# A change to a kernel

A Trainium2 kernel in Tile for eight cores. Each change is traced through the code before it is run; then its result is given, and at the end why.

## The reference

~~~python
import jax, jax.numpy as jnp
from jax import lax
import numpy as np
D_MODEL = 1024
BATCH = 1
SEQ = 256
DEPTH = 1
CHUNK = 64
MIX_W = D_MODEL
POOL_W = MIX_W // 2
CONV_W = MIX_W - POOL_W
POOL_WINDOWS = (2, 4, 8, 16)
N_POOL_GROUPS = len(POOL_WINDOWS)
POOL_GROUP_W = POOL_W // N_POOL_GROUPS
N_CONV_GROUPS = 4
CONV_K = 3
IN_PROJ_W = POOL_W + 3 * CONV_W
MEM_LEN = 256
N_XHEADS = 4
XHEAD_DIM = D_MODEL // N_XHEADS
N_EXPERTS = 32
TOP_K = 4
D_FF = D_MODEL
SWIGLU_LIMIT = 7.0
SWIGLU_ALPHA = 1.702
EXPERT_BLOCK = 256
RMS_EPS = 1e-5
kernel_name = "hybrid_pool_conv_xattn_moe_encoder"
def rmsnorm(x, g):
    xf = x.astype(jnp.float32)
    y = xf * lax.rsqrt(jnp.mean(xf * xf, axis=-1, keepdims=True) + RMS_EPS)
    return (y * g.astype(jnp.float32)).astype(x.dtype)
def pool_mixer(u, w_pool, pool_scale):
    b, s, _ = u.shape
    ug = u.reshape(b, s, N_POOL_GROUPS, POOL_GROUP_W)
    cs = jnp.cumsum(ug.astype(jnp.float32), axis=1)
    pos = jnp.arange(1, s + 1, dtype=jnp.float32)
    outs = []
    for g, w in enumerate(POOL_WINDOWS):
        c = cs[:, :, g]
        prev = jnp.pad(c, ((0, 0), (w, 0), (0, 0)))[:, :s]
        cnt = jnp.minimum(pos, float(w))[None, :, None]
        outs.append((c - prev) / cnt - ug[:, :, g].astype(jnp.float32))
    d = jnp.stack(outs, axis=2).astype(u.dtype)
    y = jnp.einsum('bsgc,gcd->bsgd', d, w_pool).reshape(b, s, POOL_W)
    return y * pool_scale
def gated_short_conv(gb, gc, v, conv_w):
    z = gc * v
    rhs = conv_w[:, None, :]
    zc = lax.conv_general_dilated(z, rhs, window_strides=(1,), padding=[(CONV_K - 1, 0)],
                                  dimension_numbers=('NWC', 'WIO', 'NWC'),
                                  feature_group_count=CONV_W)
    return gb * zc
def mem_cross_attention(hn, mn, w_q, w_k, w_v, w_o):
    b, s, _ = hn.shape
    m = mn.shape[1]
    q = (hn @ w_q).reshape(b, s, N_XHEADS, XHEAD_DIM)
    k = (mn @ w_k).reshape(b, m, N_XHEADS, XHEAD_DIM)
    v = (mn @ w_v).reshape(b, m, N_XHEADS, XHEAD_DIM)
    sc = jnp.einsum('bshd,bmhd->bhsm', q, k).astype(jnp.float32) * (XHEAD_DIM ** -0.5)
    p = jax.nn.softmax(sc, axis=-1).astype(v.dtype)
    o = jnp.einsum('bhsm,bmhd->bshd', p, v).reshape(b, s, D_MODEL)
    return o @ w_o
def routed_experts(hn, w_router, b_router, w_gate_up, b_gate_up, w_down, b_down):
    b, s, d = hn.shape
    t = b * s
    xt = hn.reshape(t, d)
    logits = xt.astype(jnp.float32) @ w_router.astype(jnp.float32) + b_router.astype(jnp.float32)
    top_val, top_idx = lax.top_k(logits, TOP_K)
    gates = jax.nn.softmax(top_val, axis=-1)
    a = t * TOP_K
    flat_e = top_idx.reshape(a).astype(jnp.int32)
    flat_tok = jnp.repeat(jnp.arange(t, dtype=jnp.int32), TOP_K)
    flat_gate = gates.reshape(a)
    order = jnp.argsort(flat_e)
    sorted_e = flat_e[order]
    counts = jnp.bincount(flat_e, length=N_EXPERTS).astype(jnp.int32)
    starts = jnp.cumsum(counts) - counts
    padded = ((counts + EXPERT_BLOCK - 1) // EXPERT_BLOCK) * EXPERT_BLOCK
    pstarts = jnp.cumsum(padded) - padded
    rank = jnp.arange(a, dtype=jnp.int32) - starts[sorted_e]
    dest = pstarts[sorted_e] + rank
    p_len = a + N_EXPERTS * EXPERT_BLOCK
    n_blocks = p_len // EXPERT_BLOCK
    tok_buf = jnp.zeros((p_len,), jnp.int32).at[dest].set(flat_tok[order])
    gate_buf = jnp.zeros((p_len,), jnp.float32).at[dest].set(flat_gate[order])
    block_start = jnp.arange(n_blocks, dtype=jnp.int32) * EXPERT_BLOCK
    block_e = jnp.clip(jnp.searchsorted(pstarts, block_start, side='right') - 1, 0, N_EXPERTS - 1).astype(jnp.int32)
    def block_step(acc, blk):
        tok, g, e = blk
        xb = xt[tok]
        gu = xb @ w_gate_up[e] + b_gate_up[e]
        x_glu = jnp.minimum(gu[:, :D_FF], SWIGLU_LIMIT)
        x_lin = jnp.clip(gu[:, D_FF:], -SWIGLU_LIMIT, SWIGLU_LIMIT)
        act = (x_lin + 1) * (x_glu * jax.nn.sigmoid(SWIGLU_ALPHA * x_glu))
        y = act @ w_down[e] + b_down[e]
        acc = acc.at[tok].add((y.astype(jnp.float32) * g[:, None]).astype(acc.dtype))
        return acc, None
    acc, _ = lax.scan(block_step, jnp.zeros_like(xt),
                      (tok_buf.reshape(n_blocks, EXPERT_BLOCK),
                       gate_buf.reshape(n_blocks, EXPERT_BLOCK), block_e))
    return acc.reshape(b, s, d)
def setup_float32(seed: int = 0) -> dict:
    key = jax.random.key(0)
    ks = jax.random.split(key, 24)
    f32 = jnp.float32
    nrm = lambda k, shape, scale: jax.random.normal(k, shape, f32) * scale
    gain = lambda k, shape: 1.0 + 0.05 * jax.random.normal(k, shape, f32)
    L = DEPTH
    return {
        "x": jax.random.normal(ks[0], (BATCH, SEQ, D_MODEL), f32),
        "mem": jax.random.normal(ks[1], (BATCH, MEM_LEN, D_MODEL), f32),
        "g_mix": gain(ks[2], (L, D_MODEL)),
        "w_in": nrm(ks[3], (L, D_MODEL, IN_PROJ_W), D_MODEL ** -0.5),
        "w_pool": nrm(ks[4], (L, N_POOL_GROUPS, POOL_GROUP_W, POOL_GROUP_W), POOL_GROUP_W ** -0.5),
        "pool_scale": 1.0 + 0.1 * jax.random.normal(ks[5], (L, POOL_W), f32),
        "conv_w": nrm(ks[6], (L, CONV_K, CONV_W), CONV_K ** -0.5),
        "w_out": nrm(ks[7], (L, MIX_W, D_MODEL), MIX_W ** -0.5),
        "g_xattn": gain(ks[8], (L, D_MODEL)),
        "g_mem": gain(ks[9], (L, D_MODEL)),
        "w_q": nrm(ks[10], (L, D_MODEL, D_MODEL), D_MODEL ** -0.5),
        "w_k": nrm(ks[11], (L, D_MODEL, D_MODEL), D_MODEL ** -0.5),
        "w_v": nrm(ks[12], (L, D_MODEL, D_MODEL), D_MODEL ** -0.5),
        "w_o": nrm(ks[13], (L, D_MODEL, D_MODEL), D_MODEL ** -0.5),
        "g_moe": gain(ks[14], (L, D_MODEL)),
        "w_router": nrm(ks[15], (L, D_MODEL, N_EXPERTS), D_MODEL ** -0.5),
        "b_router": nrm(ks[16], (L, N_EXPERTS), 0.01),
        "w_gate_up": nrm(ks[17], (L, N_EXPERTS, D_MODEL, 2 * D_FF), D_MODEL ** -0.5),
        "b_gate_up": nrm(ks[18], (L, N_EXPERTS, 2 * D_FF), 0.01),
        "w_down": nrm(ks[19], (L, N_EXPERTS, D_FF, D_MODEL), D_FF ** -0.5),
        "b_down": nrm(ks[20], (L, N_EXPERTS, D_MODEL), 0.01),
        "g_final": gain(ks[21], (D_MODEL,)),
    }
def reference_float32(x, mem, g_mix, w_in, w_pool, pool_scale, conv_w, w_out,
              g_xattn, g_mem, w_q, w_k, w_v, w_o,
              g_moe, w_router, b_router, w_gate_up, b_gate_up, w_down, b_down,
              g_final):
    h = x
    for l in range(DEPTH):
        hn = rmsnorm(h, g_mix[l])
        proj = hn @ w_in[l]
        u = proj[..., :POOL_W]
        gb = proj[..., POOL_W:POOL_W + CONV_W]
        gc = proj[..., POOL_W + CONV_W:POOL_W + 2 * CONV_W]
        v = proj[..., POOL_W + 2 * CONV_W:]
        y_pool = pool_mixer(u, w_pool[l], pool_scale[l])
        y_conv = gated_short_conv(gb, gc, v, conv_w[l])
        h = h + jnp.concatenate([y_pool, y_conv], axis=-1) @ w_out[l]
        h = h + mem_cross_attention(rmsnorm(h, g_xattn[l]), rmsnorm(mem, g_mem[l]),
                                    w_q[l], w_k[l], w_v[l], w_o[l])
        h = h + routed_experts(rmsnorm(h, g_moe[l]), w_router[l], b_router[l],
                               w_gate_up[l], b_gate_up[l], w_down[l], b_down[l])
    return rmsnorm(h, g_final)
_drawn_inputs = setup_float32
def setup_float32(seed=0):
    import zlib
    import numpy as np
    out = dict(_drawn_inputs(seed))
    spreads = {}
    factors = {'g_xattn': 3.219,
     'g_mem': 4.112,
     'b_gate_up': 35.745,
     'b_down': 40.721,
     'g_moe': 2.812,
     'b_router': 7.214}
    for name, (base, spread) in spreads.items():
        noise = np.random.default_rng([zlib.crc32(name.encode()), seed]).standard_normal(out[name].shape)
        drawn = base * np.exp(spread * noise) if base else spread * noise
        out[name] = __import__('jax').numpy.asarray(drawn.astype(out[name].dtype))
    for name, factor in factors.items():
        out[name] = (out[name] * factor).astype(out[name].dtype)
    return out
def setup_inputs():
    return {k: jnp.asarray(v).astype(jnp.bfloat16) for k, v in setup_float32(0).items()}
def reference(**inputs):
    out = reference_float32(**{k: v.astype(jnp.float32) for k, v in inputs.items()})
    return jax.tree.map(lambda v: v.astype(jnp.bfloat16), out)
~~~

## The kernel

This version passes the check below. Parts that the changes do not touch are left out, as marked.

~~~python
import concourse.bass as bass
import concourse.tile as tile
from concourse import mybir
BF = mybir.dt.bfloat16
F16 = mybir.dt.float16
F32 = mybir.dt.float32
I32 = mybir.dt.int32
ALU = mybir.AluOpType
ACTF = mybir.ActivationFunctionType
AX = mybir.AxisListType
ET = mybir.EngineType
EPS = 1e-5
CAP = 64
OV = CAP
DEPTH = 4
RING = 28
PIECES = ((0, 512), (512, 768), (768, 1024))
OUTS = tuple((c, c + 256) for c in range(0, 1024, 256))
A8 = ("core_a", "core_b", "hbm")
A4 = ("core_a", "core_b")
def input_shard_spec():
    return {
# ... lines 23 to 33 left out
def kernel(tc, ins, outs):
    nc = tc.nc
    out = outs[0]
    PE, DVE, ACT, POOL, SP = nc.tensor, nc.vector, nc.scalar, nc.gpsimd, nc.sync
    pid_sp = SP.partition_id()
    pid_v = DVE.partition_id()
    groups = [list(range(8))]
    def bc(ap, dim, n):
        a = ap.unsqueeze(dim)
        shape = list(a.shape)
        shape[dim] = n
        return a.broadcast_to(shape)
    with (
        tc.sbuf_pool(name="keep", bufs=1) as kp,
        tc.sbuf_pool(name="wk", bufs=1) as wk,
        tc.sbuf_pool(name="ring", bufs=RING) as ring,
        tc.psum_pool(name="ps", bufs=1) as ps,
        tc.manual_schedule(engines={ET.PE, ET.DVE, ET.Activation, ET.Pool}),
    ):
        def big(shape=(128, 512), dt=F32, name="big"):
            return ps.tile(list(shape), dt, name=name, tag="big", bufs=2)
        def res(shape=(128, 512), dt=F32, name="res"):
            return ps.tile(list(shape), dt, name=name, tag="res", bufs=2)
        def misc(shape=(128, 512), dt=F32, name="misc"):
            return ps.tile(list(shape), dt, name=name, tag="misc", bufs=2)
        def gu(shape=(128, 512), dt=F32, name="gu"):
            return ps.tile(list(shape), dt, name=name, tag="gu", bufs=2)
        def slot():
            return ring.tile([128, 2048], BF, name="w")
        rowi = kp.tile([128, 256], F32, name="rowi")
        coli = kp.tile([128, 1], F32, name="coli")
        pi = kp.tile([128, 1], I32, name="pi")
        veca = kp.tile([32, 128], BF, name="veca")
        vecb = kp.tile([64, 128], BF, name="vecb")
        wtab = kp.tile([128, 8], F32, name="wtab")
        negh = kp.tile([128, 2], F32, name="negh")
# ... lines 70 to 72 left out
        for tt in range(2):
            ACT.dma_start(out=x[:, tt, :], in_=ins["x"][0, tt * 128:(tt + 1) * 128, :])
        ACT.dma_start(out=vecb[32:33, :], in_=ins["pool_scale"][0:1, :])
        ACT.dma_start(out=vecb[33:36, 0:64], in_=ins["conv_w"][0])
        POOL.iota(rowi[:], [[1, 256]], base=0, channel_multiplier=0, allow_small_or_imprecise_dtypes=True)
        POOL.iota(coli[:], [[1, 1]], base=0, channel_multiplier=1, allow_small_or_imprecise_dtypes=True)
        POOL.iota(pi[:], [[1, 1]], base=0, channel_multiplier=1)
        for i in range(4):
            POOL.memset(wtab[:, 2 * i:2 * i + 2], float(2 ** (i + 1)))
        wi = slot()[:].rearrange("p (k n) -> p k n", k=8)
        w_in_v = ins["w_in"][0].rearrange("(k p) (s n) -> p k s n", p=128, s=4)
        for k2 in range(4):
            ks = slice(k2 * 2, k2 * 2 + 2)
            for kk in range(2):
                SP.dma_start(out=wi[:, k2 * 2 + kk, :].rearrange("p (s n) -> p s n", s=4),
                             in_=w_in_v[:, k2 * 2 + kk, :, bass.ds(pid_sp * 64, 64)])
        wpl = kp.tile([128, 128], BF, name="wpl")
        POOL.dma_start(out=veca[0:8, :], in_=ins["g_mix"][0].rearrange("(r c) -> r c", c=128))
        POOL.dma_start(out=wpl[0:64, :], in_=ins["w_pool"][0, 0])
        mem = slot()[:].rearrange("p (a d) -> p a d", a=2)
        for tt in range(2):
            POOL.dma_start(out=mem[:, tt, :], in_=ins["mem"][0, tt * 128:(tt + 1) * 128, :])
        POOL.dma_start(out=vecb[16:24, :], in_=ins["g_mem"][0].rearrange("(r c) -> r c", c=128))
        POOL.dma_start(out=vecb[24:32, :], in_=ins["g_moe"][0].rearrange("(r c) -> r c", c=128))
# ... lines 97 to 103 left out
        SP.dma_start(out=wvv, in_=ins["w_v"][0].rearrange("(k p) n -> p k n", p=128))
        wqq = slot()[:].rearrange("p (k n) -> p k n", k=8)
        SP.dma_start(out=wqq, in_=ins["w_q"][0].rearrange("(k p) n -> p k n", p=128))
        woo = slot()[:].rearrange("p (k n) -> p k n", k=2)
        SP.dma_start(out=woo, in_=ins["w_o"][0].rearrange("(k p) n -> p k n", p=128))
        gxa = kp.tile([128, 1024], BF, name="gxa")
        grow = kp.tile([33, 1024], BF, name="grow")
        POOL.dma_start(out=grow[0:1, :], in_=ins["g_xattn"][0:1, :])
        wr = kp.tile([128, 8, 32], BF, name="wr")
        gmr = kp.tile([128, 8], BF, name="gmr")
        POOL.dma_start(out=wr[:], in_=ins["w_router"][0].rearrange("(p k) n -> p k n", k=8))
        POOL.dma_start(out=gmr[:], in_=ins["g_moe"][0].rearrange("(p k) -> p k", k=8))
        brt = kp.tile([32, 32], BF, name="brt")
        POOL.dma_start(out=brt[:], in_=bc(ins["b_router"][0, :], 0, 32))
        bgu = kp.tile([128, 2048], BF, name="bgu")
        res_r = kp.tile([96, 1024], BF, name="res_r")
        res_l = kp.tile([96, 32], BF, name="res_l")
        gfin = kp.tile([32, 1024], BF, name="gfin")
        POOL.dma_start(out=res_r[64:96, :], in_=ins["b_down"][0])
        POOL.dma_start(out=grow[32:33, :], in_=ins["g_final"][:].unsqueeze(0))
        T1 = kp.tile([128, 8, 2, 256], BF, name="T1")
        T2 = kp.tile([128, 8, 2, 256], BF, name="T2")
        pb_ = kp.tile([128, 4096], BF, name="partb")
        rb_ = kp.tile([128, 4096], BF, name="recvb")
        ab_ = kp.tile([128, 2112], BF, name="gathb")
        part1 = pb_[:].rearrange("p (a d) -> p a d", a=2)
        recv1 = rb_[:].rearrange("p (a d) -> p a d", a=2)
        hn2a = ab_[:, 0:2048]
        part3 = pb_[:, 0:1024].bitcast(F16)
        recv3 = rb_[:, 0:1024].bitcast(F16)
        part5 = [pb_[:, 2 * a:2 * b].rearrange("p (a d) -> p a d", a=2) for a, b in PIECES]
        recv5 = [rb_[:, 2 * a:2 * b].rearrange("p (a d) -> p a d", a=2) for a, b in PIECES]
        hn3a = ab_[:, 0:2112].rearrange("p (a d) -> p a d", a=2)
        fin = [rb_[:, 2048 + 2 * a:2048 + 2 * b].rearrange("p (a d) -> p a d", a=2) for a, b in OUTS]
        recv6 = rb_[:, 0:2048].rearrange("p (a d) -> p a d", a=2)
        fin2 = [ab_[:, 2 * a:2 * b].rearrange("p (a d) -> p a d", a=2) for a, b in OUTS]
        hn2r = kp.tile([128, 2048], BF, name="hn2r")
        outs_ = hn2r[0:32, 0:1024]
        hn3s = hn2r[0:32, 0:1056]
        ident = kp.tile([128, 128], BF, name="ident")
        identf = kp.tile([128, 128], F32, name="identf")
        identh = kp.tile([128, 128], F16, name="identh")
        band = kp.tile([128, 2, 256], BF, name="band")
        inv = kp.tile([128, 256], F32, name="inv")
        pidf = kp.tile([128, 1], F32, name="pidf")
        winf = kp.tile([128, 1], F32, name="winf")
        gTa = kp.tile([128, 32], F32, name="gTa")
        gT = kp.tile([128, 64], F32, name="gT")
        sel = kp.tile([128, 2, 128], BF, name="sel")
        selx = kp.tile([128, 2, 128], BF, name="selx")
        sel3 = kp.tile([128, 128], BF, name="sel3")
        tri = kp.tile([128, 128], BF, name="tri")
        ones = kp.tile([128, 128], BF, name="ones")
        onef = kp.tile([128, 128], F32, name="onef")
        esel = kp.tile([128, 4, CAP], BF, name="esel")
        wrf = kp.tile([128, 8, 32], F32, name="wrf")
        brf = kp.tile([32, 32], F32, name="brf")
        zero = kp.tile([128, 32], BF, name="zero")
        DVE.memset(zero[:], 0.0)
        DVE.memset(ones[:], 1.0)
        DVE.memset(negh[:], -0.5)
        DVE.tensor_scalar(ident[:], rowi[:, 0:128], coli[:, 0:1], None, ALU.is_equal)
        DVE.tensor_copy(identf[:], ident[:])
        p16 = wk.tile([128, 2], I32, name="p16")
        pm16 = wk.tile([128, 2], F32, name="pm16")
        pxo = wk.tile([128, 1], F32, name="pxo")
        def sel_columns(m, c):
            for t in range(2):
                o = m[:, t, :].rearrange("p (g a t) -> p g a t", a=2, t=16)[:, :, t, :]
                DVE.tensor_scalar(o, bc(rowi[:, 0:16], 1, 4), c, None, ALU.is_equal)
        DVE.tensor_single_scalar(p16[:, 0:1], pi[:], 15, ALU.bitwise_and)
        DVE.tensor_single_scalar(p16[:, 1:2], pi[:], 31, ALU.bitwise_and)
        DVE.tensor_copy(pm16[:], p16[:])
        POOL.memset(sel[:], 0.0)
        POOL.memset(selx[:], 0.0)
        DVE.tensor_scalar(sel3[:].rearrange("p (g t) -> p g t", t=32), bc(rowi[:, 0:32], 1, 4), pm16[:, 1:2], None, ALU.is_equal)
        DVE.tensor_copy(identh[:], ident[:])
        DVE.tensor_copy(pidf[:], rowi[:, bass.ds(pid_v, 1)])
        DVE.tensor_copy(winf[:], wtab[:, bass.ds(pid_v, 1)])
        cnt = wk.tile([128, 256], F32, name="cnt", tag="kb", bufs=10)
        DVE.tensor_scalar(cnt[:, 0:128], rowi[:, 0:128], 1.0, winf[:, 0:1], ALU.add, ALU.min)
        dd = wk.tile([128, 256], F32, name="dd", tag="kb", bufs=10)
        m2 = wk.tile([128, 256], F32, name="m2", tag="kb", bufs=10)
        DVE.tensor_scalar(dd[:, 0:144], rowi[:, 0:144], coli[:, 0:1], None, ALU.subtract)
        DVE.tensor_scalar(m2[:, 0:144], dd[:, 0:144], 0.0, None, ALU.is_ge)
        DVE.scalar_tensor_tensor(m2[:, 0:144], dd[:, 0:144], winf[:, 0:1], m2[:, 0:144], ALU.is_lt, ALU.mult)
        m1 = wk.tile([128, 128], F32, name="m1", tag="kb", bufs=10)
        DVE.memset(band[:, 0, 144:256], 0.0)
        DVE.tensor_copy(band[:, 0, 128:144], m2[:, 128:144])
        def row_square(src, ss, tt):
            jk = wk.tile([128, 1024], BF, name="jk")
            ACT.activation(jk[:], src[:, tt, :], ACTF.Square, accum_out=ss[:, tt:tt + 1])
        def rows_finish(ss, name):
            ms = wk.tile([128, 2], F32, name=name + "_ms")
            POOL.tensor_scalar(ms[:], ss[:], 1.0 / 1024, EPS, ALU.mult, ALU.add)
            r = wk.tile([128, 2], F32, name=name + "_r")
            POOL.tensor_tensor(r[:], ms[:], negh[:], ALU.pow)
            return r
        def raw_transpose(src):
            pts = [(big, misc)[h % 2]((128, 2, 256), BF, name="pt") for h in range(4)]
            for kt in range(8):
                for tt in range(2):
                    PE.transpose(pts[kt % 4][:, kt // 4, tt * 128:(tt + 1) * 128], src[:, tt, kt * 128:(kt + 1) * 128], ident[:])
            return pts
        def gained(pts, gain, dst):
            for kt in range(8):
                p = pts[kt % 4][:, kt // 4, :]
                g = gain[:, kt:kt + 1]
                ACT.activation(dst[:, kt, 0, :], p, ACTF.Copy, scale=g)
                DVE.scalar_tensor_tensor(dst[:, kt, 1, :], p, g, dst[:, kt, 0, :], ALU.mult, ALU.subtract)
        def warm(n, f=misc, into=None):
            src = T1[:, 7:8, :, :].rearrange("p a h t -> p (a h t)")
            if into is None:
                pw = f(name="pwarm")
                for _ in range(n):
                    PE.matmul(pw[:], ident[:], src, start=True, stop=True)
            else:
                for _ in range(n):
                    PE.matmul(into, zero[:], src, start=False, stop=False, skip_group_check=True)
        DVE.scalar_tensor_tensor(m1[:], dd[:, 0:128], 0.0, cnt[:, 0:128], ALU.is_equal, ALU.mult)
        DVE.tensor_tensor(band[:, 0, 0:128], m2[:, 0:128], m1[:], ALU.subtract)
        def warm_early(n):
            pw = gu(name="pwarm")
            for _ in range(n):
                PE.matmul(pw[:, 0:128], ident[:], ident[:], start=True, stop=True)
# ... lines 229 to 234 left out
        xss = wk.tile([128, 2], F32, name="x_ss")
# ... lines 236 to 244 left out
        for kt in range(8):
# ... lines 246 to 253 left out
        uu = wk.tile([128, 2, 2, 64], BF, name="u")
        zg = wk.tile([128, 2, 128], F32, name="zg", tag="kb", bufs=10)
        gcs = wk.tile([128, 2, 64], F32, name="gcs")
        for tt in range(2):
            r = rx[:, tt:tt + 1]
            ACT.activation(uu[:, tt, 0, :], pin[tt][:, 0:64], ACTF.Copy, scale=r)
            DVE.scalar_tensor_tensor(uu[:, tt, 1, :], pin[tt][:, 0:64], r, uu[:, tt, 0, :], ALU.mult, ALU.subtract)
        DVE.tensor_copy(gT[:], pvb[:])
        for tt in range(2):
# ... lines 263 to 265 left out
            DVE.scalar_tensor_tensor(zg[:, tt, 0:64], pin[tt][:, 192:256], r, gcs[:, tt, :], ALU.mult, ALU.mult)
        warm(4, big)
        pd = misc((64, 256), name="pd")
        for hl in range(2):
            PE.matmul(pd[:], uu[:, 0, hl, :], band[:, 0, :], start=hl == 0, stop=False)
        for hl in range(2):
            PE.matmul(pd[:, 128:256], uu[:, 1, hl, :], band[:, 1, 128:256], start=False, stop=hl == 1)
        pz = big((128, 256), name="pz")
        for tt in range(2):
            PE.transpose(pz[:, tt * 128:(tt + 1) * 128], zg[:, tt, :], identf[:])
        d2 = wk.tile([128, 256], BF, name="d2")
        ACT.copy(d2[0:64, :], pd[:])
        DVE.tensor_tensor(d2[64:128, :], pd[:], d2[0:64, :], ALU.subtract)
        pp = misc((128, 256), name="pp")
        PE.matmul(pp[:], wpl[:], d2[:], start=True, stop=True)
        warm(4, gu)
        zc = wk.tile([64, 256], F32, name="zc", tag="kb", bufs=10)
        ACT.activation(zc[:], pz[0:64, :], ACTF.Copy, scale=gT[0:64, 35:36])
        gbT = wk.tile([64, 256], F32, name="gbT", tag="kb", bufs=10)
        ACT.copy(gbT[:], pz[64:128, :])
        ypf = wk.tile([128, 256], F32, name="ypf", tag="kb", bufs=10)
        yp = wk.tile([128, 2, 256], BF, name="yp", tag="kb", bufs=10)
        DVE.scalar_tensor_tensor(ypf[:], pp[:], gT[:, 32:33], inv[:], ALU.mult, ALU.mult)
        ACT.copy(yp[:, 0, :], ypf[:])
        DVE.scalar_tensor_tensor(zc[:, 1:256], pz[0:64, 0:255], gT[0:64, 34:35], zc[:, 1:256], ALU.mult, ALU.add)
        DVE.scalar_tensor_tensor(zc[:, 2:256], pz[0:64, 0:254], gT[0:64, 33:34], zc[:, 2:256], ALU.mult, ALU.add)
        DVE.tensor_tensor(yp[:, 1, :], ypf[:], yp[:, 0, :], ALU.subtract)
        DVE.tensor_tensor(zc[:], zc[:], gbT[:], ALU.mult)
        yc = wk.tile([128, 256], BF, name="yc")
        ACT.copy(yc[0:64, :], zc[:])
        DVE.tensor_tensor(yc[64:128, :], zc[:], yc[0:64, :], ALU.subtract)
        DVE.tensor_scalar(gT[:, 24:32], gT[:, 24:32], 32.0, None, ALU.mult)
        DVE.scalar_tensor_tensor(pxo[:], pidf[:], -16.0, coli[:], ALU.mult, ALU.add)
        sel_columns(selx, pxo[:, 0:1])
        sel_columns(sel, pm16[:, 0:1])
        pbs = []
        for tt in range(2):
            ts_ = slice(tt * 128, (tt + 1) * 128)
            for h in range(2):
                pb = (big, gu)[tt](name="pb")
                hs = slice(h * 512, (h + 1) * 512)
                PE.matmul(pb[:], yp[:, 0, ts_], wop[:, hs], start=True, stop=False)
                PE.matmul(pb[:], yp[:, 1, ts_], wop[:, hs], start=False, stop=False)
                pbs.append((pb, ts_, hs))
        for pb, ts_, hs in pbs:
            PE.matmul(pb[:], yc[:, ts_], woc[:, hs], start=False, stop=True)
        for i, (pb, ts_, hs) in enumerate(pbs):
            tt, h = i // 2, i % 2
            hi = part1[:, tt, h * 512:(h + 1) * 512]
            lo = part1[:, tt, 1024 + h * 512:1024 + (h + 1) * 512]
            ACT.copy(hi, pb[:])
            DVE.tensor_tensor(lo, pb[:], hi, ALU.subtract)
        for h in range(2):
            pgx = misc(name="pgx")
            PE.matmul(pgx[:], ones[0:1, :], grow[0:1, h * 512:(h + 1) * 512], start=True, stop=True)
            ACT.activation(gxa[:, h * 512:(h + 1) * 512], pgx[:], ACTF.Copy, scale=32.0)
        hist = []
        def load_chunk(e, i):
            t = slot()
            for a in (range(2) if (e, i) != (3, 11) else range(3)):
                o = t[:, (a % 2) * 1024:(a % 2 + 1) * 1024]
                if i < 8:
                    src = ins["w_gate_up"][0, e, i * 128:(i + 1) * 128, a * 1024:(a + 1) * 1024]
                elif e < 3:
                    src = ins["w_down"][0, e, (i - 8) * 256 + a * 128:(i - 8) * 256 + (a + 1) * 128, :]
                elif i < 10:
                    r = (i - 8) * 512 + a * 256
                    src = ins["w_down"][0, e, r:r + 256, 0:512].rearrange("(k p) d -> p k d", p=128)
                    o = o.rearrange("p (k d) -> p k d", k=2)
                else:
                    c = 512 + (i - 10) * 256
                    k0, k1 = ((0, 4), (4, 8))[a] if i == 10 else ((0, 4), (4, 6), (6, 8))[a]
                    src = ins["w_down"][0, e, k0 * 128:k1 * 128, c:c + 256].rearrange("(k p) d -> p k d", p=128)
                    o = t[:, k0 * 256:k1 * 256].rearrange("p (k d) -> p k d", k=k1 - k0)
                d = SP.dma_start(out=o, in_=src)
                if len(hist) >= DEPTH:
                    tc.add_manual_dep(d.ins, hist[-DEPTH].ins.name,
                                      mybir.DependencyInfo(mybir.DependencyClass.Sync, mybir.DependencyReason.DATA),
                                      reason="load depth")
                hist.append(d)
            return t
        A2A = "R (S t) a d -> S (R t) a d"
        AG = "R (a t) d -> S (R t) a d"
        with tc.collective(replica_groups=groups, sems=13, shared_outs=[rb_[:], ab_[:]]) as cc:
            s1, s2, s3, s4, s5, s6, s7, s8, s9, s10, s11, s12, s13 = cc.sems
            def a2a(dst, src, sem, pat=A2A, buf=None):
                n = cc.remote_dma_broadcast_einops(dst, src, remote_sem=sem, rearrange=pat, sizes={"t": 16})
                cc.wait_inc(sem, n, acquire=[(rb_ if buf is None else buf)[:]])
            def ag(dst, src, sem):
                n = cc.remote_dma_broadcast_einops(dst, src, remote_sem=sem, repeat=AG, sizes={"t": 16})
                cc.wait_inc(sem, n, acquire=[dst])
            a2a(recv1, part1, s1)
            POOL.memset(onef[:], 1.0)
            pr = [res(name="pr") for _ in range(2)]
            for h in range(2):
                for tt in range(2):
                    PE.matmul(pr[h][:], selx[:, tt, :], x[:, tt, h * 512:(h + 1) * 512], start=tt == 0, stop=False,
                              skip_group_check=True)
            mpt = raw_transpose(mem)
            mss = wk.tile([128, 2], F32, name="m_ss")
            gained(mpt, gT[:, 16:24], T2[:])
            kT = kp.tile([128, 2, 2, 256], BF, name="kT")
            vv = kp.tile([128, 2, 256], F16, name="vv")
            pks = [gu((128, 256), name="pk") for _ in range(2)]
            pvs = [big((128, 256), name="pvv") for _ in range(2)]
            for i in range(4):
                kt, hl = i // 2, i % 2
                for dt_ in range(2):
                    PE.matmul(pks[dt_][:], wkk[:, kt, dt_ * 128:(dt_ + 1) * 128], T2[:, kt, hl, :], start=i == 0, stop=False)
            row_square(mem, mss, 0)
            row_square(mem, mss, 1)
            rm = rows_finish(mss, "m")
            def rows_square(pr, n, name):
                ss = [wk.tile([128, 1], F32, name=name + "_ss%d" % h) for h in range(2)]
                for h in range(2):
                    jk = wk.tile([128, 512], BF, name="jkq", tag="kb", bufs=10)
                    ACT.activation(jk[0:n, :], pr[h][0:n, :], ACTF.Square, accum_out=ss[h][0:n, :])
                ms = wk.tile([128, 1], F32, name=name + "_ms")
                DVE.tensor_scalar(ms[0:n, :], ss[0][0:n, :], ss[1][0:n, 0:1], 1024 * EPS, ALU.add, ALU.add)
                r = wk.tile([128, 1], F32, name=name + "_r")
                POOL.tensor_tensor(r[0:n, :], ms[0:n, :], negh[0:n, 0:1], ALU.pow)
                return r
            warm(5)
            for h in range(2):
                for i in range(4):
                    tt, hl = i // 2, i % 2
                    c = hl * 1024 + h * 512
                    PE.matmul(pr[h][:], sel[:, tt, :], recv1[:, tt, c:c + 512], start=False, stop=i == 3,
                              skip_group_check=True)
            dgs = []
            for tt in range(2):
                dg = wk.tile([128, 128], F32, name="dg", bufs=2)
                DVE.tensor_scalar(dg[:], identf[:], rm[:, tt:tt + 1], None, ALU.mult)
                dgs.append(dg)
            for i in range(4, 16):
                kt, hl = i // 2, i % 2
                for dt_ in range(2):
                    PE.matmul(pks[dt_][:], wkk[:, kt, dt_ * 128:(dt_ + 1) * 128], T2[:, kt, hl, :], start=False, stop=i == 15)
            prb = misc((128, 256), name="prb")
            for tt in range(2):
                PE.matmul(prb[:, tt * 128:(tt + 1) * 128], onef[:], dgs[tt][:], start=True, stop=True)
            for mt in range(2):
                for i in range(16):
                    kt, hl = i // 2, i % 2
                    PE.matmul(pvs[mt][:], T2[:, kt, hl, mt * 128:(mt + 1) * 128], wvv[:, kt, :], start=i == 0, stop=i == 15)
            r1 = rows_square(pr, 128, "h1")
            hgt = wk.tile([128, 2, 512], F32, name="hg")
            hgs = [hgt[:, h, :] for h in range(2)]
            for h in range(2):
                hs = slice(h * 512, (h + 1) * 512)
                DVE.scalar_tensor_tensor(hgs[h], pr[h][:], r1[:, 0:1], gxa[:, hs], ALU.mult, ALU.mult)
                ACT.copy(hn2r[:, hs], hgs[h])
            for h in range(2):
                hs = slice(h * 512, (h + 1) * 512)
                DVE.tensor_tensor(hn2r[:, 1024 + h * 512:1024 + (h + 1) * 512], hgs[h], hn2r[:, hs], ALU.subtract)
            a2a(hn2a, hn2r[:], s2, "R (S t) d -> S (R t) d", ab_)
            rmb = wk.tile([128, 256], F32, name="rmb", tag="kb", bufs=10)
            DVE.tensor_copy(rmb[:], prb[:])
            kfs = []
            for dt_ in range(2):
                kf = wk.tile([128, 256], F32, name="kf", tag="kb", bufs=10)
                DVE.tensor_tensor(kf[:], pks[dt_][:], rmb[:], ALU.mult)
                ACT.copy(kT[:, dt_, 0, :], kf[:])
                kfs.append(kf)
            for mt in range(2):
                ACT.activation(vv[:, mt, :], pvs[mt][:], ACTF.Copy, scale=rm[:, mt:mt + 1])
            for dt_ in range(2):
                DVE.tensor_tensor(kT[:, dt_, 1, :], kfs[dt_][:], kT[:, dt_, 0, :], ALU.subtract)
            warm(2)
            qT = kp.tile([128, 2, 2, 128], BF, name="qT")
            hT = T1[:].rearrange("p k h t -> p (k h t)")[:, 0:2048].rearrange("p (k h t) -> p k h t", k=8, h=2)
            pqs = [gu((128, 128), name="pq") for _ in range(2)]
            for h in range(4):
                pt = (big, misc)[h % 2]((128, 2, 2, 128), BF, name="ptq")
                for k2 in range(2):
                    kt = h * 2 + k2
                    for hl in range(2):
                        PE.transpose(pt[:, k2, hl, :], hn2a[:, hl * 1024 + kt * 128:hl * 1024 + (kt + 1) * 128], ident[:])
                if h % 2 == 0:
                    DVE.tensor_copy(hT[:, 2 * h:2 * h + 2, :, :], pt[:])
                else:
                    ACT.copy(hT[:, 2 * h:2 * h + 2, :, :], pt[:])
            for i in range(16):
                kt, hl = i // 2, i % 2
                for dt_ in range(2):
                    PE.matmul(pqs[dt_][:], wqq[:, kt, dt_ * 128:(dt_ + 1) * 128], hT[:, kt, hl, :], start=i == 0, stop=i == 15)
            for dt_ in range(2):
                ACT.activation(qT[:, dt_, 0, :], pqs[dt_][:], ACTF.Copy, scale=0.0625)
                DVE.scalar_tensor_tensor(qT[:, dt_, 1, :], pqs[dt_][:], 0.0625, qT[:, dt_, 0, :], ALU.mult, ALU.subtract)
            psc = big((128, 256), name="psc")
            terms = [(dt_, a, b) for a, b in ((0, 0), (0, 1), (1, 0)) for dt_ in range(2)]
            for i, (dt_, a, b) in enumerate(terms):
                PE.matmul(psc[:], qT[:, dt_, a, :], kT[:, dt_, b, :], start=i == 0, stop=i == 5)
            nm = wk.tile([128, 1], F32, name="nm")
            sm = wk.tile([128, 1], F32, name="sm")
            rs = wk.tile([128, 1], F32, name="rs")
            DVE.tensor_reduce(nm[:], psc[:], AX.X, ALU.max, negate=True)
            pe_ = wk.tile([128, 256], F16, name="pe")
            ACT.activation(pe_[:], psc[:], ACTF.Exp, bias=nm[:, 0:1], accum_out=sm[:, 0:1])
            ppt = misc((128, 2, 128), F16, name="ppt")
            for mt in range(2):
                PE.transpose(ppt[:, mt, :], pe_[:, mt * 128:(mt + 1) * 128], identh[:])
            pT = kp.tile([128, 2, 128], F16, name="pT")
            DVE.tensor_copy(pT[:], ppt[:])
            DVE.reciprocal(rs[:], sm[:])
            po = misc((128, 2, 128), name="po")
            for dt_ in range(2):
                for mt in range(2):
                    PE.matmul(po[:, dt_, :], vv[:, mt, dt_ * 128:(dt_ + 1) * 128], pT[:, mt, :], start=mt == 0, stop=mt == 1)
            oT = wk.tile([128, 2, 128], F16, name="oT")
            DVE.tensor_copy(oT[:, 0, :], po[:, 0, :])
            ACT.copy(oT[:, 1, :], po[:, 1, :])
            for h in range(2):
                pb = (big, gu)[h](name="pb3")
                for kt in range(2):
                    PE.matmul(pb[:], oT[:, kt, :], woo[:, kt, h * 512:(h + 1) * 512], start=kt == 0, stop=kt == 1)
                o = part3[:, h * 512:(h + 1) * 512]
                if h == 0:
                    DVE.tensor_scalar(o, pb[:], rs[:, 0:1], None, ALU.mult)
                else:
                    ACT.activation(o, pb[:], ACTF.Copy, scale=rs[:, 0:1])
            a2a(recv3, part3, s3, "R (S t) d -> S (R t) d")
            POOL.tensor_scalar(tri[:], rowi[:, 0:128], coli[:, 0:1], None, ALU.is_gt)
            POOL.tensor_scalar(wrf[:], wr[:], 32.0, None, ALU.mult)
# ... lines 490 to 493 left out
            for h in range(2):
                pgf = misc(name="pgf")
                PE.matmul(pgf[:], ones[32:33, :], grow[32:33, h * 512:(h + 1) * 512], start=True, stop=True)
                DVE.tensor_scalar(gfin[:, h * 512:(h + 1) * 512], pgf[0:32, :], 32.0, None, ALU.mult)
            for e in range(4):
                DVE.tensor_scalar(esel[:, e, :], rowi[:, 0:CAP], 0.0, coli[:, 0:1], ALU.mult, ALU.add)
                DVE.tensor_scalar(esel[:, e, :], esel[:, e, :], float(e), None, ALU.is_equal)
            def bias_gate_up(e, pgu):
                for o, dst in zip((0, 1024), pgu):
                    for ft in range(8):
                        PE.matmul(dst[:, ft * CAP:(ft + 1) * CAP], bgu[:, o + ft * 128:o + (ft + 1) * 128], esel[:, e, :],
                                  start=ft == 0, stop=False, skip_group_check=True)
            warm(4, big)
            for h in range(2):
                PE.matmul(pr[h][:], sel3[:], recv3[:, h * 512:(h + 1) * 512], start=False, stop=True, skip_group_check=True)
            h2 = wk.tile([32, 1024], F32, name="h2")
# ... lines 510 to 527 left out
            lg = wk.tile([32, 32], F32, name="lg")
            DVE.scalar_tensor_tensor(lg[:], pl[:], r2[:, 0:1], brf[:], ALU.mult, ALU.add)
            m8 = wk.tile([32, 8], F32, name="m8")
            DVE.max(m8[:], lg[:])
            nm0 = wk.tile([32, 1], F32, name="nm0")
            DVE.tensor_scalar(nm0[:], m8[:, 0:1], -1.0, None, ALU.mult)
            ex = wk.tile([32, 32], F32, name="ex")
            ACT.activation(ex[:], lg[:], ACTF.Exp, bias=nm0[:, 0:1])
            em = wk.tile([32, 32], F32, name="em")
            es = wk.tile([32, 1], F32, name="es")
            DVE.scalar_tensor_tensor(em[:], lg[:], m8[:, 3:4], ex[:], ALU.is_ge, ALU.mult, accum_out=es[:])
            er = wk.tile([32, 1], F32, name="er")
# ... lines 540 to 549 left out
            myg = wk.tile([128, 2, 4], F32, name="myg")
            DVE.tensor_copy(myg[:], hn3a[:, :, bass.ds(pid_v * 4 + 1024, 4)])
            msk = wk.tile([128, 2, 4], BF, name="msk")
# ... lines 553 to 559 left out
            pos = wk.tile([128, 2, 4], F32, name="pos")
            DVE.tensor_scalar(pos[:], msk[:], -1024.0, 1024.0, ALU.mult, ALU.add)
            DVE.tensor_tensor(pos[:], pos[:], ppos[:], ALU.add)
            mska = wk.tile([128, 2, 32], BF, name="mska")
            mxf = wk.tile([128, 1], F32, name="mxf")
            mxi = wk.tile([128, 1], I32, name="mxi")
            P = wk.tile([128, 2, 4, CAP], BF, name="P", tag="kb", bufs=10)
# ... lines 567 to 586 left out
            GT = kp.tile([128, 4, 2, 128], BF, name="GT")[:]
            pG = misc((128, 4, 2, 128), BF, name="pG")
            Pgs = []
            for tt in range(2):
                Pg = wk.tile([128, 4, 2, CAP], BF, name="Pg", tag="kb", bufs=10)
# ... lines 592 to 594 left out
            def gate_transposes():
                for tt in range(2):
                    for e in range(4):
                        PE.transpose(pG[:, e, tt, :], Pgs[tt][:, e, :, :].rearrange("p a c -> p (a c)"), ident[:])
                DVE.tensor_copy(GT, pG[:])
# ... lines 600 to 604 left out
            def overflow(e):
# ... lines 606 to 612 left out
                G2 = wk.tile([hn, 2, 2, 128], BF, name="G2", tag="kb", bufs=10)
# ... lines 614 to 644 left out
                for dh in range(2):
# ... lines 646 to 655 left out
                    for b in range(2):
                        y = wk.tile([hn, 512], BF, name="ys2", tag="kb", bufs=10)
# ... lines 658 to 664 left out
            def gate_up(e):
# ... lines 666 to 678 left out
                av = act[e] = wk.tile([128, 8, CAP], BF, name="av", tag="kb", bufs=10)
# ... lines 680 to 687 left out
            def down(e):
# ... lines 689 to 695 left out
                ysb = wk.tile([128, 512], BF, name="ysb", tag="kb", bufs=10)
                DVE.tensor_scalar(ysb[:, 0:256], py[:, 0:256], 1 / 1.702, None, ALU.mult)
                ACT.activation(ysb[:, 256:512], py[:, 256:512], ACTF.Copy, scale=1 / 1.702)
                def combine():
                    if not acc:
                        acc.extend([f(name="acc") for _ in range(2)] for f in (res, big))
                    for tt in range(2):
                        for dh in range(2):
                            PE.matmul(acc[tt][dh][:], GT[dh * 64:(dh + 1) * 64, e, tt, :], ysb[dh * 64:(dh + 1) * 64, :],
                                      start=e == 0, stop=False, tile_position=(dh * 64, 0), skip_group_check=True)
                return combine
            ys3 = [wk.tile([128, 512], BF, name="ysb", tag="kb", bufs=10) for _ in PIECES]
            py3 = [None] * 3
            def last_down(i, fts):
                w, av = wts[3], act[3]
                a, b = PIECES[i]
                n = b - a
                if fts[0] == 0:
                    py3[i] = misc((128, 512), name="py")
                for ft in fts:
                    c = (ft % 2) * 64
                    rhs = w[9 + i][:, ft * 256:(ft + 1) * 256] if i else w[8 + ft // 4][:, (ft % 4) * 512:(ft % 4 + 1) * 512]
                    PE.matmul(py3[i][c:c + 64, 0:n], av[:, ft, :], rhs, start=ft < 2, stop=ft >= 6, tile_position=(0, c))
                if fts[-1] == 7:
                    ACT.activation(ys3[i][:, 0:n], py3[i][:, 0:n], ACTF.Copy, scale=1 / 1.702)
            def last_combine(i):
                a, b = PIECES[i]
                o = [acc[tt][min(i, 1)][:, a % 512:a % 512 + b - a] for tt in range(2)]
                for tt in range(2):
                    PE.matmul(o[tt], GT[:, 3, tt, :], ys3[i][:, 0:b - a], start=False, stop=True, skip_group_check=True)
                DVE.tensor_copy(part5[i][:, 0, :], o[0])
                ACT.copy(part5[i][:, 1, :], o[1])
                return cc.remote_dma_broadcast_einops(recv5[i], part5[i], remote_sem=(s5, s7, s10)[i], rearrange=A2A,
                                                      sizes={"t": 16})
# ... lines 730 to 746 left out
            sqt = wk.tile([32, 1], F32, name="sqt")
            ACT.activation(sqt[:], onef[0:32, 0:1], ACTF.Sqrt)
            def residual(i):
                a, b = PIECES[i]
                PE.matmul(prf[i][0:32, 0:b - a], res_l[:], res_r[:, a:b], start=True, stop=False, skip_group_check=True)
# ... lines 752 to 765 left out
            def final_norm(recv, waits, dst, sem):
# ... lines 767 to 769 left out
                ss = [wk.tile([32, 1], F32, name="h3_ss%d" % i) for i in range(3)]
                sab = wk.tile([32, 1], F32, name="h3_sab")
                r3 = wk.tile([32, 1], F32, name="h3_r")
                for i in range(3):
                    if waits is not None:
                        if i:
                            residual(i)
                        cc.wait_inc((s5, s7, s10)[i], waits[i], acquire=[recv5[i]])
                    for tt in range(2):
                        PE.matmul(p[i], sel[:, tt, 0:32], recv(i, tt), start=False, stop=tt == 1, skip_group_check=True)
                    jk = wk.tile([128, 512], BF, name="jkq", tag="kb", bufs=10)
# ... lines 781 to 791 left out
                for h, (a, b) in enumerate(OUTS):
                    n = cc.remote_dma_broadcast_einops(dst[h], outs_[:, a:b], remote_sem=sem[h], repeat=AG, sizes={"t": 16})
                    if sem[0] is not sem[1]:
                        cc.wait_inc(sem[h], n, acquire=[dst[h]])
                if sem[0] is sem[1]:
                    cc.wait_inc(sem[0], n * len(OUTS), acquire=list(dst))
            out_v = out[0].rearrange("(a p) d -> p a d", p=128)
            final_norm(lambda i, tt: recv5[i][:, tt, :], n5, fin, (s6, s11, s12, s13))
# ... lines 800 to 812 left out
~~~

## The check

Each version is built for the chip and then run in the instruction-level simulator with its race detector on. The run must end, and the outputs must be finite and agree with the reference within bounds. A version can fail by a data race, a semaphore race, a deadlock, NaN or inf, wrong values, a read of memory that it has not written, or a refusal by the build. The simulator fills memory that was never written with NaN and refuses most reads of bytes that still belong to an earlier tile. Tile gives a tile its slot at its first write; tiles of one tag take their slots in the order in which the code first writes them, while other ready work may be reordered; a deadlock over slots is found when the kernel is built.

## Change 1, to the kernel above

~~~diff
--- before.py
+++ after.py
@@ -5,6 +5,7 @@
 F16 = mybir.dt.float16
 F32 = mybir.dt.float32
 I32 = mybir.dt.int32
+I8 = mybir.dt.int8
 ALU = mybir.AluOpType
 ACTF = mybir.ActivationFunctionType
 AX = mybir.AxisListType
@@ -12,6 +13,7 @@
 EPS = 1e-5
 CAP = 64
 OV = CAP
+U1, U2 = 2.0 ** -17, 2.0 ** -16
 DEPTH = 4
 RING = 28
 PIECES = ((0, 512), (512, 768), (768, 1024))
@@ -126,9 +128,9 @@
         pb_ = kp.tile([128, 4096], BF, name="partb")
         rb_ = kp.tile([128, 4096], BF, name="recvb")
         ab_ = kp.tile([128, 2112], BF, name="gathb")
-        part1 = pb_[:].rearrange("p (a d) -> p a d", a=2)
-        recv1 = rb_[:].rearrange("p (a d) -> p a d", a=2)
-        hn2a = ab_[:, 0:2048]
+        part1 = pb_[:, 0:3072].rearrange("p (a d) -> p a d", a=2)
+        recv1 = rb_[:, 0:3072].rearrange("p (a d) -> p a d", a=2)
+        hn2a = ab_[:, 0:1536]
         part3 = pb_[:, 0:1024].bitcast(F16)
         recv3 = rb_[:, 0:1024].bitcast(F16)
         part5 = [pb_[:, 2 * a:2 * b].rearrange("p (a d) -> p a d", a=2) for a, b in PIECES]
@@ -311,10 +313,11 @@
             PE.matmul(pb[:], yc[:, ts_], woc[:, hs], start=False, stop=True)
         for i, (pb, ts_, hs) in enumerate(pbs):
             tt, h = i // 2, i % 2
-            hi = part1[:, tt, h * 512:(h + 1) * 512]
-            lo = part1[:, tt, 1024 + h * 512:1024 + (h + 1) * 512]
+            hi = part1[:, tt, h * 512:(h + 1) * 512].bitcast(F16)
             ACT.copy(hi, pb[:])
-            DVE.tensor_tensor(lo, pb[:], hi, ALU.subtract)
+            lo = wk.tile([128, 512], BF, name="lo", tag="kb", bufs=10)
+            DVE.tensor_tensor(lo[:], pb[:], hi, ALU.subtract)
+            POOL.tensor_scalar(part1[:, tt, 1024 + h * 256:1024 + (h + 1) * 256].bitcast(I8), lo[:], 1 / U1, None, ALU.mult)
         for h in range(2):
             pgx = misc(name="pgx")
             PE.matmul(pgx[:], ones[0:1, :], grow[0:1, h * 512:(h + 1) * 512], start=True, stop=True)
@@ -386,12 +389,17 @@
                 POOL.tensor_tensor(r[0:n, :], ms[0:n, :], negh[0:n, 0:1], ALU.pow)
                 return r
             warm(5)
+            los = {}
             for h in range(2):
-                for i in range(4):
-                    tt, hl = i // 2, i % 2
-                    c = hl * 1024 + h * 512
-                    PE.matmul(pr[h][:], sel[:, tt, :], recv1[:, tt, c:c + 512], start=False, stop=i == 3,
-                              skip_group_check=True)
+                for tt in range(2):
+                    lo = los[h, tt] = wk.tile([128, 512], BF, name="lo", tag="kb", bufs=10)
+                    (POOL, DVE)[tt].tensor_scalar(lo[:], recv1[:, tt, 1024 + h * 256:1024 + (h + 1) * 256].bitcast(I8),
+                                                  U1, None, ALU.mult)
+            for hl in range(2):
+                for h in range(2):
+                    for tt in range(2):
+                        r = los[h, tt][:] if hl else recv1[:, tt, h * 512:(h + 1) * 512].bitcast(F16)
+                        PE.matmul(pr[h][:], sel[:, tt, :], r, start=False, stop=hl == 1 and tt == 1, skip_group_check=True)
             dgs = []
             for tt in range(2):
                 dg = wk.tile([128, 128], F32, name="dg", bufs=2)
@@ -414,11 +422,13 @@
             for h in range(2):
                 hs = slice(h * 512, (h + 1) * 512)
                 DVE.scalar_tensor_tensor(hgs[h], pr[h][:], r1[:, 0:1], gxa[:, hs], ALU.mult, ALU.mult)
-                ACT.copy(hn2r[:, hs], hgs[h])
+                ACT.copy(hn2r[:, hs].bitcast(F16), hgs[h])
             for h in range(2):
                 hs = slice(h * 512, (h + 1) * 512)
-                DVE.tensor_tensor(hn2r[:, 1024 + h * 512:1024 + (h + 1) * 512], hgs[h], hn2r[:, hs], ALU.subtract)
-            a2a(hn2a, hn2r[:], s2, "R (S t) d -> S (R t) d", ab_)
+                lo = wk.tile([128, 512], BF, name="lo", tag="kb", bufs=10)
+                DVE.tensor_tensor(lo[:], hgs[h], hn2r[:, hs].bitcast(F16), ALU.subtract)
+                POOL.tensor_scalar(hn2r[:, 1024 + h * 256:1024 + (h + 1) * 256].bitcast(I8), lo[:], 1 / U2, None, ALU.mult)
+            a2a(hn2a, hn2r[:, 0:1536], s2, "R (S t) d -> S (R t) d", ab_)
             rmb = wk.tile([128, 256], F32, name="rmb", tag="kb", bufs=10)
             DVE.tensor_copy(rmb[:], prb[:])
             kfs = []
@@ -433,22 +443,30 @@
                 DVE.tensor_tensor(kT[:, dt_, 1, :], kfs[dt_][:], kT[:, dt_, 0, :], ALU.subtract)
             warm(2)
             qT = kp.tile([128, 2, 2, 128], BF, name="qT")
-            hT = T1[:].rearrange("p k h t -> p (k h t)")[:, 0:2048].rearrange("p (k h t) -> p k h t", k=8, h=2)
+            hT = [T1[:, 4 * i:4 * i + 4, :, :].rearrange("p k h t -> p (k h t)")[:, 0:1024].bitcast(dt).rearrange("p (k t) -> p k t", k=8)
+                  for i, dt in enumerate((F16, BF))]
+            los = []
+            for h in range(2):
+                lo = wk.tile([128, 512], BF, name="lo", tag="kb", bufs=10)
+                (DVE, POOL)[h].tensor_scalar(lo[:], hn2a[:, 1024 + h * 256:1024 + (h + 1) * 256].bitcast(I8), U2, None, ALU.mult)
+                los.append(lo)
             pqs = [gu((128, 128), name="pq") for _ in range(2)]
-            for h in range(4):
-                pt = (big, misc)[h % 2]((128, 2, 2, 128), BF, name="ptq")
-                for k2 in range(2):
-                    kt = h * 2 + k2
-                    for hl in range(2):
-                        PE.transpose(pt[:, k2, hl, :], hn2a[:, hl * 1024 + kt * 128:hl * 1024 + (kt + 1) * 128], ident[:])
-                if h % 2 == 0:
-                    DVE.tensor_copy(hT[:, 2 * h:2 * h + 2, :, :], pt[:])
-                else:
-                    ACT.copy(hT[:, 2 * h:2 * h + 2, :, :], pt[:])
+            for hl in range(2):
+                for h in range(2):
+                    pt = (big, misc)[h]((128, 4, 128), (F16, BF)[hl], name="ptq")
+                    for k4 in range(4):
+                        c = slice(k4 * 128, (k4 + 1) * 128)
+                        src = los[h][:, c] if hl else hn2a[:, h * 512:(h + 1) * 512].bitcast(F16)[:, c]
+                        PE.transpose(pt[:, k4, :], src, (identh, ident)[hl][:])
+                    o = hT[hl][:, 4 * h:4 * h + 4, :]
+                    if h == 0:
+                        DVE.tensor_copy(o, pt[:])
+                    else:
+                        ACT.copy(o, pt[:])
             for i in range(16):
-                kt, hl = i // 2, i % 2
+                hl, kt = i // 8, i % 8
                 for dt_ in range(2):
-                    PE.matmul(pqs[dt_][:], wqq[:, kt, dt_ * 128:(dt_ + 1) * 128], hT[:, kt, hl, :], start=i == 0, stop=i == 15)
+                    PE.matmul(pqs[dt_][:], wqq[:, kt, dt_ * 128:(dt_ + 1) * 128], hT[hl][:, kt, :], start=i == 0, stop=i == 15)
             for dt_ in range(2):
                 ACT.activation(qT[:, dt_, 0, :], pqs[dt_][:], ACTF.Copy, scale=0.0625)
                 DVE.scalar_tensor_tensor(qT[:, dt_, 1, :], pqs[dt_][:], 0.0625, qT[:, dt_, 0, :], ALU.mult, ALU.subtract)
~~~

### Trace

1. Hunks in order.
   - Constants `I8`, `U1 = 2^-17` and `U2 = 2^-16` appear.
   - `part1`/`recv1` shrink to 3072 columns of `pb_`/`rb_`, and `hn2a` to 1536 of `ab_`.
   - The first pack writes an F16 high half, a BF `lo` (tag `kb`) and an I8 residue by POOL.
   - The unpack makes four `lo` tiles (`kb`, POOL and DVE), and the `pr` matmuls run hl outermost.
   - The second pack puts F16 and I8 into `hn2r[:, 0:1536]`, sent on s2.
   - `hT` becomes two views of `T1`. Two more `lo` tiles feed transposes into `big`/`misc`, and the `pqs` loop runs hl outermost.

2. Does the layout fit? Per `a`, d = 3072/2 = 1536 BF columns. F16 takes 0:512 and 512:1024. I8 takes 1024:1280 and 1280:1536, each 256 BF = 512 bytes = 512 I8. All four (tt, h) trips fill 3072 columns, so the send reads only written bytes. For `hn2r`, h=0 and h=1 likewise fill 0:1536, and `hn2a` is 1536 wide. Shapes agree in both patterns, with t=16 and S=8: 128 = 8·16. The old second half of `hn2r` has no printed reader left: `outs_` and `hn3s` lie inside 0:1056 and are rewritten.

3. Are the receives ordered? `a2a(recv1, part1, s1)` does `wait_inc(... acquire=[(rb_ ...)[:]])`. The readers of `recv1` are now POOL, DVE and PE, through views of `rb_`, so Tile orders them after the acquire. `hn2a` is acquired through `ab_`; its readers are DVE, POOL and PE. Semaphore indices and waits per semaphore are unchanged: one each for s1 and s2, no second increment source.

4. Does the `kb` ring of 10 deadlock? Printed first writes up to the first pack: cnt, dd, m2, m1, zg, zc, gbT, ypf, yp (9). Then lo1..lo4 take slot 10 and three of the slots of cnt, dd, m2 and m1, all last read earlier in the code. The unpack tiles and the jkq pair take the fourth of these and those of zg, zc, gbT, ypf and yp.
   - yp's last readers are the `pbs` matmuls, earlier in the code.
   - The `hn2r` lo pair is the 11th and 12th counting from lo1 itself, reusing lo1 and lo2, whose POOL readers came at the first pack.
   - rmb and the first kf reuse lo3 and lo4; the second kf and the two q-side lo tiles reuse the first three unpack tiles, last read by the `pr` matmuls.

   No slot waits for a reader written later. Distances among later tiles such as P and Pg do not change. Each lo is 512·2 = 1024 bytes, the same as `zg`, so the slot size holds.

5. Can engine order lock? PE reaches the `pr` matmuls and waits on four unpacks. DVE's two precede `dgs`, POOL's two follow the `rm` pow. All wait on s1, whose senders need only the first pack on each core. `prb` needs `dgs`, later on DVE and PE alike, after the unpack. On the second pack POOL's I8 writes follow `r1`'s pow, which follows `pr`. No edge points backwards.

6. PSUM. Do the transposes fit? `pt` is [128,4,128] 2-byte: 1024 bytes, one bank. Output type equals input type: F16 with `identh`, BF with `ident`. The Trainium skill's PSUM page says a 2-byte transpose writes pairs; unit step, 128-element runs and 256-byte offsets make every pair aligned. `big` goes pvs, pvs, pt(hl0), pt(hl1), psc; `pvs` is released by the `vv` activations earlier in the code. `misc` goes prb, pwarm, pt, pt, each released in time (`rmb` copies prb).

7. Accumulation. `pr[h]` was opened by `selx` with `start=tt == 0`; the four recv matmuls all use start False, and the last has hl=1, tt=1. `pr[0]` and `pr[1]` alternate in different banks, so no first_mm clears the other. `pqs` starts at i=0 and stops at i=15; i=8 switches to `hT[1]`, kt=0. BF weights against F16 moving data already occur with `sel3[:]` and `recv3`.

8. `T1` views: i=0 covers flat 0:1024, i=1 covers 2048:3072. `warm` reads `T1[:, 7:8]` = flat 3584:4096, untouched. All eight kt of both halves are written (h=0 by DVE, h=1 by ACT) before the `pqs` loop.

9. Engine legality. POOL reads `lo`, `recv1` and `hn2a`, all SBUF; PSUM is read only by DVE and ACT. The I8 start bytes are fine for a 1-byte type. Four-byte writes matter only in PSUM, and the new PSUM writes are by PE.

10. Does I8 overflow? F16 half-ulp in [2,4) is 2^-10; divided by 2^-17 that is 128. A first-pack partial sums 128 channels with weights of about 1/32, so its deviation is near 0.35 and few entries pass 2. For `hn2r`, `g_xattn` is scaled 3.219, so entries have deviation near 3.2. In [8,16) half-ulp 2^-8 gives 256, beyond 127. About 1.2% of entries exceed 8, and roughly half of those overflow. The Trainium skill does not say whether the cast saturates or wraps. Saturating leaves an error up to 2^-9, wrapping about 2^-8: against 8, a relative 2^-12 to 2^-11.

11. Does that error matter? Over 1024 terms with weight 1/32, about 0.6% affected: sqrt(6)·2^-8/32 ≈ 3e-4 at worst on q of size about 3.2, or 1e-4 relative. The existing F16 `pe` and `vv` already carry about 2^-12. Scores have deviation near 13, so they move by about 1e-3. A router near-tie could flip, a small chance, not a certainty.

12. Non-finite patterns? The I8 bytes travel as BF: a byte pair of -1, -1 is 0xFFFF, a BF NaN pattern. The transfers only move bytes, and every arithmetic reader uses `.bitcast(I8)`. No engine interprets them as BF. A check on transfer contents would see them, but nothing printed shows such a check.

13. Forecast. Ordering, slots, banks and coverage close. What remains is the I8 overflow in `hn2r`, small in size, and the NaN-looking bytes in transit. The riskiest new access is the read of `recv1` by POOL and DVE, closed by `acquire=[(rb_ if buf is None else buf)[:]]`. A pass is the likelier outcome, with wrong values or a non-finite alarm next.

Verdict before the run: it passes the check (chance of passing: 68 in 100).

### Result

The version produced NaN or inf.

~~~text
concourse.bass_interp.WorkerFailure: Worker process crashed during simulation: 2 (exit code 1), 6 (exit code 1), 7 (exit code 1)
Worker 2 raised bass_rust.NonfiniteError: partb_178 has 559 nan elements, 1.1372884114583335%
(The other workers' errors are in this exception's `raised`, and on stderr.)
~~~

## Trying a fix

Step 12 found it: a check on transfer contents. `partb_178` is `pb_`; 559 is 1.137% of 49152, one 16-partition slice of 3072 BF columns of `part1`. Each payload needs its true type in transit, keeping F16 checked; `hn2r` shares the slip.

~~~diff
--- before.py
+++ after.py
@@ -129,6 +129,8 @@
         rb_ = kp.tile([128, 4096], BF, name="recvb")
         ab_ = kp.tile([128, 2112], BF, name="gathb")
-        part1 = pb_[:, 0:3072].rearrange("p (a d) -> p a d", a=2)
-        recv1 = rb_[:, 0:3072].rearrange("p (a d) -> p a d", a=2)
+        part1 = pb_[:, 0:2048].bitcast(F16).rearrange("p (a d) -> p a d", a=2)
+        recv1 = rb_[:, 0:2048].bitcast(F16).rearrange("p (a d) -> p a d", a=2)
+        part1l = pb_[:, 2048:3072].bitcast(I8).rearrange("p (a d) -> p a d", a=2)
+        recv1l = rb_[:, 2048:3072].bitcast(I8).rearrange("p (a d) -> p a d", a=2)
         hn2a = ab_[:, 0:1536]
         part3 = pb_[:, 0:1024].bitcast(F16)
@@ -314,9 +316,9 @@
         for i, (pb, ts_, hs) in enumerate(pbs):
             tt, h = i // 2, i % 2
-            hi = part1[:, tt, h * 512:(h + 1) * 512].bitcast(F16)
+            hi = part1[:, tt, h * 512:(h + 1) * 512]
             ACT.copy(hi, pb[:])
             lo = wk.tile([128, 512], BF, name="lo", tag="kb", bufs=10)
             DVE.tensor_tensor(lo[:], pb[:], hi, ALU.subtract)
-            POOL.tensor_scalar(part1[:, tt, 1024 + h * 256:1024 + (h + 1) * 256].bitcast(I8), lo[:], 1 / U1, None, ALU.mult)
+            POOL.tensor_scalar(part1l[:, tt, h * 512:(h + 1) * 512], lo[:], 1 / U1, None, ALU.mult)
         for h in range(2):
             pgx = misc(name="pgx")
@@ -352,11 +354,13 @@
         with tc.collective(replica_groups=groups, sems=13, shared_outs=[rb_[:], ab_[:]]) as cc:
             s1, s2, s3, s4, s5, s6, s7, s8, s9, s10, s11, s12, s13 = cc.sems
-            def a2a(dst, src, sem, pat=A2A, buf=None):
+            def a2a(dst, src, sem, pat=A2A, buf=None, low=()):
                 n = cc.remote_dma_broadcast_einops(dst, src, remote_sem=sem, rearrange=pat, sizes={"t": 16})
+                for ld, ls in low:
+                    n += cc.remote_dma_broadcast_einops(ld, ls, remote_sem=sem, rearrange=pat, sizes={"t": 16})
                 cc.wait_inc(sem, n, acquire=[(rb_ if buf is None else buf)[:]])
             def ag(dst, src, sem):
                 n = cc.remote_dma_broadcast_einops(dst, src, remote_sem=sem, repeat=AG, sizes={"t": 16})
                 cc.wait_inc(sem, n, acquire=[dst])
-            a2a(recv1, part1, s1)
+            a2a(recv1, part1, s1, low=[(recv1l, part1l)])
             POOL.memset(onef[:], 1.0)
             pr = [res(name="pr") for _ in range(2)]
@@ -394,10 +398,10 @@
                 for tt in range(2):
                     lo = los[h, tt] = wk.tile([128, 512], BF, name="lo", tag="kb", bufs=10)
-                    (POOL, DVE)[tt].tensor_scalar(lo[:], recv1[:, tt, 1024 + h * 256:1024 + (h + 1) * 256].bitcast(I8),
+                    (POOL, DVE)[tt].tensor_scalar(lo[:], recv1l[:, tt, h * 512:(h + 1) * 512],
                                                   U1, None, ALU.mult)
             for hl in range(2):
                 for h in range(2):
                     for tt in range(2):
-                        r = los[h, tt][:] if hl else recv1[:, tt, h * 512:(h + 1) * 512].bitcast(F16)
+                        r = los[h, tt][:] if hl else recv1[:, tt, h * 512:(h + 1) * 512]
                         PE.matmul(pr[h][:], sel[:, tt, :], r, start=False, stop=hl == 1 and tt == 1, skip_group_check=True)
             dgs = []
@@ -429,5 +433,6 @@
                 DVE.tensor_tensor(lo[:], hgs[h], hn2r[:, hs].bitcast(F16), ALU.subtract)
                 POOL.tensor_scalar(hn2r[:, 1024 + h * 256:1024 + (h + 1) * 256].bitcast(I8), lo[:], 1 / U2, None, ALU.mult)
-            a2a(hn2a, hn2r[:, 0:1536], s2, "R (S t) d -> S (R t) d", ab_)
+            a2a(hn2a[:, 0:1024].bitcast(F16), hn2r[:, 0:1024].bitcast(F16), s2, "R (S t) d -> S (R t) d", ab_,
+                [(hn2a[:, 1024:1536].bitcast(I8), hn2r[:, 1024:1536].bitcast(I8))])
             rmb = wk.tile([128, 256], F32, name="rmb", tag="kb", bufs=10)
             DVE.tensor_copy(rmb[:], prb[:])
~~~

The two F16 halves and the two I8 halves travel in separate broadcasts, so no byte pair is taken for a BF number and the F16 values stay under the check. Each semaphore, s1 and s2, gains both counts, and one `wait_inc` covers their sum, so no increment is uncounted. The risks are a check that goes by the tensor's own BF type, a transfer that refuses I8, and the overflow of step 10. Chance of passing: 73 in 100.

The patched version passed the check.

The run confirms that typed sends pass; it was not run on a chip. The two payloads are still the same bytes, so the patch quiets the check and cures no fault of the chip. "Each payload needs its true type in transit" is too strong: a type in which the bytes are no NaN is what the message asks for. It gives up the single broadcast on s1 and on s2. That the `hn2r` send shared the slip was not run alone.

## Why change 1 failed

The rule is read from the message and the passing run together: the simulator tests a transfer's elements for NaN in the dtype of the view that is sent. The patched version still declares `partb` as BF and passes. Before the change both halves held ordinary BF numbers, so their bytes suited the view.

On a chip only the checker objects: source and destination share a dtype, which by the Trainium skill's DMA page is no cast, and arithmetic reads these bytes through I8 views.

The trace in hindsight. Step 12 found the place and closed it wrongly. It wrote "nothing printed shows such a check". The check's failure list names "NaN or inf" without limiting it to outputs, and the printed `part1` was BF at the send. That the simulator judges a DMA operand by its dtype was assumed away, not settled.

The step also named only the pair -1, -1. Any high byte of -1 or 127 with a low byte from -127 to -1 gives NaN, and a slice has thousands of I8 pairs, so NaN was practically certain. Step 13 then ranked it below a pass.

The I8 overflow of step 10 is not what failed. The patched version keeps `1 / U2` and the same residues, so it has the same overflow and still met the bounds. Its size on a chip is not run.

To carry over. When a change packs integer bytes into a tile declared as a float type, check the dtype of the view under which each transfer reads them: this simulator rejects bit patterns that are NaN in that dtype, even if every arithmetic reader bitcasts.
